# A change to a kernel

A Trainium2 kernel in raw Bass. Each change is traced through the code before it is run; then its result is given, and at the end why.

## The inputs

From the reference program:

~~~python
D_MODEL = 1024
BATCH = 1
SEQ = 512
DEPTH = 2
GRID_W = 64
CTX_LEN = 256
N_MIXERS = 2
NORM_EPS = 1e-6
DN_QK_HEADS = 8
DN_V_HEADS = 16
DN_HEAD_K = 128
DN_HEAD_V = 128
DN_KEY_DIM = DN_QK_HEADS * DN_HEAD_K
DN_VAL_DIM = DN_V_HEADS * DN_HEAD_V
DN_CONV_DIM = 2 * DN_KEY_DIM + DN_VAL_DIM
DN_CONV_K = 5
DN_CHUNK = 64
DN_IN_DIM = DN_CONV_DIM + DN_VAL_DIM + 4 * DN_V_HEADS
DT_MIN = 0.001
DT_MAX = 0.1
ATT_Q_HEADS = 8
ATT_KV_HEADS = 2
ATT_HEAD_DIM = 128
ATT_Q_DIM = ATT_Q_HEADS * ATT_HEAD_DIM
ATT_KV_DIM = ATT_KV_HEADS * ATT_HEAD_DIM
ATT_IN_DIM = ATT_Q_DIM + 2 * ATT_KV_DIM + ATT_Q_DIM
ATT_BLOCK = 128
ROPE_THETA = 10000.0
N_DN_LAYERS = (DEPTH + N_MIXERS - 1) // N_MIXERS
N_ATT_LAYERS = DEPTH // N_MIXERS
F32 = jnp.float32
DEPTH_2 = 1
N_MEM = 256
MAX_POS_OFFSET = 1024
BLOCK = 128
RMS_EPS = 1e-6
NEG_INF = -1e30
MLA_HEADS = 8
MLA_NOPE = 64
MLA_ROPE = 32
MLA_V = 64
MLA_QK_DIM = MLA_NOPE + MLA_ROPE
MLA_Q_RANK = 384
MLA_KV_RANK = 256
DIL_GROUPS = 3
def setup_inputs(seed=0):
    out = dict(first_inputs(seed))
    for name, value in second_inputs(seed + 1).items():
        if name != "x":
            out[name + "_2"] = value
    return out
def setup_inputs(seed=0):
    import zlib
    import numpy as np
    out = dict(_drawn_inputs(seed))
    spreads = {}
    factors = {'norm_g': 6.398,
     'dn_o_norm_g': 8.0,
     'att_q_norm_g': 8.0,
     'att_k_norm_g': 8.0,
     'mla_q_norm_2': 3.714,
     'g_mem_2': 3.301,
     'conv_b_2': 6.98}
    for name, (base, spread) in spreads.items():
        noise = np.random.default_rng([zlib.crc32(name.encode()), seed]).standard_normal(out[name].shape)
        drawn = base * np.exp(spread * noise) if base else spread * noise
        out[name] = __import__('jax').numpy.asarray(drawn.astype(out[name].dtype))
    for name, factor in factors.items():
        out[name] = (out[name] * factor).astype(out[name].dtype)
    return out
~~~

## The kernel

This version passes the check below. Parts that the changes do not touch are left out, as marked.

~~~python
import math
from contextlib import ExitStack
import numpy as np
import concourse.bass as bass
from concourse import mybir
F32 = mybir.dt.float32
I32 = mybir.dt.int32
ALU = mybir.AluOpType
ACT = mybir.ActivationFunctionType
AX = mybir.AxisListType.X
MUL, ADD, SUB = ALU.mult, ALU.add, ALU.subtract
LN_SET = "natural_log_exp_and_others"
T_ALL, T_CTX, T_LAT = 768, 256, 512
EPS = 1e-6
class Queue:
    def __init__(self, new_sem, name):
        self.new_sem, self.name, self.part = new_sem, name, 0
        self.ops, self.met = [], {}
        self.sem, self.count = new_sem(name + "0"), 0
        self.last = None
    def wait(self, *toks):
        for tok in toks:
            if tok is None:
                continue
            if isinstance(tok, list):
                self.wait(*tok)
                continue
            sem, value = tok
            if self.met.get(id(sem), 0) < value:
                self.met[id(sem)] = value
                self.ops.append(lambda e, s=sem, v=value: e.wait_ge(s, v))
    def do(self, make, *toks, chain=True):
        if self.count >= 30000:
            self.wait(self.last)
            self.part += 1
            self.sem, self.count = self.new_sem(f"{self.name}{self.part}"), 0
        self.wait(*toks)
        if chain:
            self.wait(self.last)
        self.count += 1
        self.ops.append(lambda e, m=make, s=self.sem: m(e).then_inc(s, 1))
        self.last = (self.sem, self.count)
        return self.last
    def quiet(self, make):
        self.ops.append(lambda e, m=make: m(e))
    def dma(self, sem, dst, src, *toks):
        self.wait(*toks)
        sem.count += 16
        self.ops.append(lambda e, d=dst, s=src, h=sem.sem: e.dma_start(d, s).then_inc(h, 16))
        return (sem.sem, sem.count)
    def play(self, e):
        for op in self.ops:
            op(e)
class _Dma:
    def __init__(self, sem):
        self.sem, self.count = sem, 0
def bc(ap, axis, shape):
    return ap.unsqueeze(axis).to_broadcast(shape)
CONST = {}
NCONST = 0
# ... lines 61 to 68 left out
    def put(name, value):
        a[:, slice(*CONST[name])] = value
# ... lines 71 to 99 left out
def axial_tables():
    t = np.arange(512)
    row, col = (t // 64).astype(np.float32), (t % 64).astype(np.float32)
    inv = np.float32(10000.0) ** (-np.arange(0, 64, 2, dtype=np.float32) / np.float32(64))
    ang = np.zeros((128, 512), np.float32)
    for m in range(128):
        ang[m] = (row if m < 64 else col) * inv[m % 32]
    return np.concatenate([np.cos(ang), np.sin(ang)], 1).astype(np.float32)
NEG = -1e30
def bias_tables():
# ... lines 110 to 113 left out
    def table(slope, dist, valid, dilation):
        out.append(np.where(valid, -slope * (dist * dilation).astype(np.float32), np.float32(NEG)))
    for h in range(4):
        table(slopes[3 * h], r + 128 - c, c >= r, 1)
# ... lines 118 to 120 left out
    for h in range(4):
        table(slopes[3 * h + 2], r - c, (r >= c) & (r // 32 == c // 32), 16)
    out.append(np.zeros((128, 384)))
    out.append(np.where(r >= c, np.float32(0), np.float32(NEG)))
    return np.concatenate(out, 1).astype(np.float32)
VECS = {}
NVEC = 0
# ... lines 128 to 132 left out
def program(nc, D, stop=None):
    ctx = ExitStack()
    with ctx:
        def new_sem(name):
            return ctx.enter_context(nc.semaphore(name))
        WORDS = 53200
        arena = ctx.enter_context(nc.sbuf_tensor("arena", [128, WORDS], F32))
        ps = ctx.enter_context(nc.psum_tensor("ps", [128, 8, 512], F32))
        psf = ps[:, :, :].rearrange("p b n -> p (b n)")
        top = [0]
        def take(n):
            a = top[0]
            top[0] += n
            assert top[0] <= WORDS, top[0]
            return arena[:, a:a + n]
        pe, dve, act, pool, sp = (Queue(new_sem, n) for n in ("pe", "dve", "act", "pool", "sp"))
        def dsem(name):
            return _Dma(new_sem(name))
        def mm(out, lhsT, rhs, start, stop):
            pe.quiet(lambda e: e.matmul(out, lhsT, rhs, start=start, stop=stop))
        def mmt(out, lhsT, rhs, start, stop):
            return pe.do(lambda e: e.matmul(out, lhsT, rhs, start=start, stop=stop), chain=False)
        def tr(out, src, n=128):
            pe.quiet(lambda e: e.transpose(out, src, ident[0:n, 0:n]))
        def trt(out, src, n=128):
            return pe.do(lambda e: e.transpose(out, src, ident[0:n, 0:n]), chain=False)
        def vtt(out, a, b, op, *toks):
            return dve.do(lambda e: e.tensor_tensor(out, a, b, op), *toks)
        def vts(out, a, s1, s2, op0, op1, *toks):
            if op1 is None:
                return dve.do(lambda e: e.tensor_scalar(out, a, s1, s2, op0), *toks)
            return dve.do(lambda e: e.tensor_scalar(out, a, s1, s2, op0, op1), *toks)
        def vstt(out, a, s, b, op0, op1, *toks):
            return dve.do(lambda e: e.scalar_tensor_tensor(out, a, s, b, op0, op1), *toks)
        def vcopy(out, a, *toks):
            return dve.do(lambda e: e.tensor_copy(out, a), *toks)
        def ptt(out, a, b, op, *toks):
            return pool.do(lambda e: e.tensor_tensor(out, a, b, op), *toks)
        def aact(out, a, func, *toks, bias=None, scale=None, accum=None):
            kw = {}
            if bias is not None:
                kw["bias"] = bias
            if scale is not None:
                kw["scale"] = scale
            if accum is not None:
                kw["accum_out"] = accum
            return act.do(lambda e: e.activation(out, a, func, **kw), *toks)
        def acopy(out, a, *toks, scale=None):
            return aact(out, a, ACT.Copy, *toks, scale=scale)
        def table(name):
            act.quiet(lambda e: e.preload_act_table_set(name))
        def finish_block():
            block = ctx.enter_context(nc.Block())
            @block.tensor
            def _(e):
                pe.play(e)
            @block.vector
            def _(e):
                dve.play(e)
            @block.scalar
            def _(e):
                act.play(e)
            @block.gpsimd
            def _(e):
                pool.play(e)
            @block.sync
            def _(e):
                sp.play(e)
        cst = take(NCONST)
        vec = take(NVEC)
        def K(name, a=0, b=None):
            lo, hi = CONST[name]
            return cst[:, lo + a:hi if b is None else lo + b]
        def V(name, a=0, b=None):
            lo, hi = VECS[name]
            return vec[:, lo + a:hi if b is None else lo + b]
# ... lines 209 to 213 left out
        RING, SLOT = 2, 4096
# ... lines 215 to 217 left out
        def wload(*parts):
            i = ring_at[0] % len(ring)
            ring_at[0] += 1
            tok, at = None, 0
            for src in parts:
                n = src.shape[1]
                tok = sp.dma(ring_sem[i], ring[i][:, at:at + n], src, ring_free[i])
                at += n
            return i, ring[i], tok
# ... lines 227 to 241 left out
        bank_free = [None] * 8
        def modulation(layer):
# ... lines 244 to 263 left out
            vts(ga, m[:, 8:16, :], 1.0, None, ADD, None)
            t_mod.append(vtt(ga, ga, bc(V("norm_g", layer * 8, layer * 8 + 8), 2, [128, 8, 2]), MUL))
        modulation(0)
        table(LN_SET)
        def modv(layer, c, v):
            return mod[:, layer * 48 + 2 * c + v:layer * 48 + 2 * c + v + 1]
        def gAv(layer, c, v):
            return gA[:, layer * 16 + 2 * c + v:layer * 16 + 2 * c + v + 1]
        SEGS = [(256, 512, 0), (0, 256, 1)]
        def mean_square(src, n, width, banks, sq, ready, rstd, free, div):
            t = None
            wide = width > 512
            sqt = [None] * len(sq)
            for k in range(n):
                s = sq[k % len(sq)]
                t_sq = aact(s[:, 0:width], src(k), ACT.Square, ready, sqt[k % len(sq)])
                pe.wait(t_sq, free)
                if wide:
                    mm(psf[:, banks * 512:banks * 512 + 512], ones, s[:, 0:512], k == 0, k == n - 1)
# ... lines 283 to 291 left out
        def modulate(layer, out, between=None):
            t_r, _ = mean_square(lambda k: hT[:, k * T_ALL:(k + 1) * T_ALL], 8, T_ALL, 3, sq,
                                 [t_h, t_mod, bank_free[3], bank_free[4]], rstd, None, 1024.0)
            if between:
                between()
            t = None
            for k in range(8):
                o = out[:, k * T_ALL:(k + 1) * T_ALL]
                vtt(o, hT[:, k * T_ALL:(k + 1) * T_ALL], rstd, MUL, t_r, t_mod[layer])
                for a, n, v in SEGS:
                    t = vts(o[:, a:a + n], o[:, a:a + n], gAv(layer, k, v), modv(layer, k, v), MUL, ADD)
            return t
# ... lines 304 to 322 left out
        bank_free[0] = t
# ... lines 324 to 339 left out
        for d in range(2):
            mm(ps[:, 1, d * 96:d * 96 + 96].rearrange("p (c h) -> p c h", c=6),
               K("tri", d * 128, d * 128 + 128), gv[:, d], True, True)
            mm(ps[:, 1, 192 + d * 96:192 + d * 96 + 96].rearrange("p (c h) -> p c h", c=6),
               K("strict", d * 128, d * 128 + 128), gv[:, d], True, True)
        t = mmt(ps[:, 2, 0:192], ones, gt, True, True)
        def dch(x):
            return x.rearrange("p (c d h) -> p d c h", c=6, d=2)
        for d in range(2):
            aact(dch(eg)[:, d], ps[:, 1, d * 96:d * 96 + 96].rearrange("p (c h) -> p c h", c=6), ACT.Exp, t)
            aact(dch(kdec)[:, d], ps[:, 1, 192 + d * 96:192 + d * 96 + 96].rearrange("p (c h) -> p c h", c=6),
                 ACT.Exp)
        t = aact(gl, ps[:, 2, 0:192], ACT.Exp)
        bank_free[1] = bank_free[2] = t
        t_small = vts(neg_eg, eg, -1.0, None, MUL, None, t)
        top[0] = mark_a
        def cols(x, c, d, h0, n=2):
            a = c * 32 + d * 16 + h0
            return x[:, a:a + n]
        qT = [take(T_ALL) for _ in range(2)]
        kT = [take(T_ALL) for _ in range(2)]
        kN = [take(T_ALL) for _ in range(2)]
        vN = [take(2 * T_ALL) for _ in range(2)]
        zg = take(2 * T_ALL)
        onorm = take(128)
        t_on = act.dma(s_small, onorm, D["o_norm_g"].partition_broadcast(128), t_small)
        Yf = take(6 * 512)
        PT = take(6 * 512)
        S = take(512)
        rr, vn, vd, qs = (take(512) for _ in range(4))
        oF, oB = take(6 * 256), take(6 * 256)
        mark_s = top[0]
        raw = [take(774), take(774)]
        cv = [take(770) for _ in range(4)]
        sqA = take(T_ALL)
        rsA = take(T_ALL)
        end_p = top[0]
        top[0] = mark_s
        slots = [[take(512) for _ in range(5)] for _ in range(3)]
        top[0] = max(top[0], end_p)
        def u4(x):
            return x.rearrange("p (d h s) -> p d h s", d=2, h=2)
        prev = {}
        def project(j):
            par = j % 2
            i, w, t_w = wload(D["w_dn"][j])
            wv = w.rearrange("p (k m) -> p k m", k=8)
            for r in raw:
                pool.do(lambda e, r=r: e.memset(r[:, 0:2], 0.0), prev.get("slots"))
                pool.do(lambda e, r=r: e.memset(r[:, 258:260], 0.0))
                t_pad = pool.do(lambda e, r=r: e.memset(r[:, 772:774], 0.0))
            t_c, t_s, t_qk = [None] * 4, [None] * 4, [None] * 2
            dst = [qT[par], kT[par]]
            def tile_(n, b):
                pe.wait(t_w, bank_free[b], bank_free[b + 1], t_u)
                for k in range(8):
                    mm(ps[:, b, :], wv[:, k, n * 128:n * 128 + 128],
                       uT[:, k * T_ALL + 256:(k + 1) * T_ALL], k == 0, k == 7)
                    t = (mmt if k == 7 else mm)(ps[:, b + 1, 0:256], wv[:, k, n * 128:n * 128 + 128],
                                                uT[:, k * T_ALL:k * T_ALL + 256], k == 0, k == 7)
                    if k == 3:
                        yield
                r = raw[n % 2]
                acopy(r[:, 260:772], ps[:, b, :], t, prev.get(("raw", n % 2)), prev.get("slots"))
                t = acopy(r[:, 2:258], ps[:, b + 1, 0:256])
                bank_free[b] = bank_free[b + 1] = t
                cw = V("conv", 5 * (4 * j + n), 5 * (4 * j + n) + 5)
                vts(cv[n], r[:, 0:770], cw[:, 0:1], None, MUL, None, t, t_pad, prev.get("cv"))
                for q in range(1, 5):
                    t = vstt(cv[n], r[:, q:q + 770], cw[:, q:q + 1], cv[n], MUL, ADD)
                prev[("raw", n % 2)] = t_c[n] = t
                yield
            def norm(n):
                x = dst[n]
                t = vtt(sqA, x, x, MUL, t_s[n], prev.get("sqA"))
                pe.wait(t, bank_free[2], bank_free[3])
                mm(ps[:, 2, :], ones, sqA[:, 0:512], True, True)
                t = mmt(ps[:, 3, 0:256], ones, sqA[:, 512:768], True, True)
                prev["sqA"] = t
                t = aact(rsA, psf[:, 1024:1024 + T_ALL], ACT.Ln, t, prev.get("rsA"), bias=eps)
# ... lines 420 to 424 left out
                t_qk[n] = prev["rsA"] = vtt(x, x, rsA, MUL, t)
            yield from tile_(0, 0)
            yield from tile_(1, 2)
            for n in range(2):
                aact(dst[n][:, 0:256], cv[n][:, 0:256], ACT.Silu, t_c[n], prev.get(("qk", par)))
                t_s[n] = aact(dst[n][:, 256:768], cv[n][:, 258:770], ACT.Silu)
            table(LN_SET)
            yield from tile_(2, 0)
            norm(0)
            yield
            yield from tile_(3, 0)
            ring_free[i] = bank_free[0]
            norm(1)
            yield
            for n in (2, 3):
                aact(cv[n][:, 0:256], cv[n][:, 0:256], ACT.Silu, t_c[n])
                t_s[n] = aact(cv[n][:, 258:770], cv[n][:, 258:770], ACT.Silu)
            table(LN_SET)
            vv = vN[par].rearrange("p (c h e) -> p c h e", c=6, h=2)
            t_v = []
            for h in range(2):
                src = cv[2 + h]
                b = 2 * h
                pe.wait(t_s[2 + h], bank_free[b], bank_free[b + 1])
                for c in range(6):
                    a = c * 128 + (2 if c >= 2 else 0)
                    t = (trt if c == 5 else tr)(ps[:, b + c // 4, (c % 4) * 128:(c % 4) * 128 + 128],
                                                src[:, a:a + 128])
                t = vcopy(vv[:, :, h, :], psf[:, b * 512:b * 512 + T_ALL].rearrange("p (c e) -> p c e", c=6),
                          t, prev.get(("vN", par)))
                bank_free[b] = bank_free[b + 1] = t
                t_v.append(t)
            pe.wait(t_qk[1], bank_free[0], bank_free[1], prev.get(("kN", par)))
            for c in range(6):
                t = (trt if c == 5 else tr)(ps[:, c // 4, (c % 4) * 128:(c % 4) * 128 + 128],
                                            kT[par][:, c * 128:c * 128 + 128])
            t = acopy(kN[par], psf[:, 0:T_ALL], t, prev.get(("kN", par)))
            bank_free[0] = bank_free[1] = t
            prev["cv"] = t_v[1]
            prev["p_done"] = [t_v[1], t, t_qk[1]]
            return_[0] = (t_qk, t, t_v, None)
        def project_z(j, made):
            i, w, t_w = wload(D["w_z"][j])
            wv = w[:, 0:2048].rearrange("p (k m) -> p k m", k=8)
            for c in range(6):
                b = (c // 2) % 2
                if c % 2 == 0:
                    pe.wait(t_w, bank_free[b])
                for k in range(8):
                    t = (mmt if k == 7 else mm)(ps[:, b, (c % 2) * 256:(c % 2) * 256 + 256],
                                                uT[:, k * T_ALL + c * 128:k * T_ALL + c * 128 + 128],
                                                wv[:, k, :], k == 0, k == 7)
                    if k == 3:
                        yield
                if c % 2:
                    bank_free[b] = t_z = aact(zg[:, (c // 2) * 512:(c // 2) * 512 + 512], ps[:, b, :], ACT.Silu,
                                              t, prev.get("zg"))
                    table(LN_SET)
                yield
            ring_free[i] = t
            made[0] = pool.do(lambda e: e.tensor_tensor(
                zg.rearrange("p (c n) -> p c n", n=128), zg.rearrange("p (c n) -> p c n", n=128),
                bc(onorm, 1, [128, 12, 128]), MUL), t_z, t_on)
        return_ = [None]
        def invert(j, c, slot, made, out):
            par = j % 2
            t_qk = made[0]
            T1, KB, AT, Y, X = slots[slot]
            NB, Q = KB, T1
            b0, b1 = 2 + 2 * slot, 3 + 2 * slot
            h0 = 2 * j
            gsl = gt.rearrange("p (c d h) -> p c d h", c=6, d=2)[:, c, :, h0:h0 + 2]
            t = pool.do(lambda e: e.tensor_tensor(
                u4(X), bc(K("strict").rearrange("p (d s) -> p d s", d=2), 2, [128, 2, 2, 128]),
                bc(gsl, 3, [128, 2, 2, 128]), MUL), t_g, made[0], prev.get("p_done"), prev.get(("slot", slot)))
            pe.wait(t, bank_free[b0])
            for u in range(4):
                t = (mmt if u == 3 else mm)(ps[:, b0, u * 128:u * 128 + 128], X[:, u * 128:u * 128 + 128],
                                            K("tri", (u // 2) * 128, (u // 2) * 128 + 128), True, True)
            t_e = aact(T1, ps[:, b0, :], ACT.Exp, t, prev.get("p_done"), prev.get(("slot", slot)))
            yield
            kc, qc = kT[par][:, c * 128:c * 128 + 128], qT[par][:, c * 128:c * 128 + 128]
            pe.wait(t_qk, bank_free[b1])
            mm(ps[:, b1, 0:128], kc, kc, True, True)
            t = mmt(ps[:, b1, 128:256], kc, qc, True, True)
            for u in range(4):
                bcol = cols(beta, c, u // 2, h0 + u % 2, 1)
                t_kb = acopy(KB[:, u * 128:u * 128 + 128], ps[:, b1, 0:128], t, t_small, scale=bcol)
            vtt(u4(T1), u4(T1), bc(K("tri").rearrange("p (d s) -> p d s", d=2), 2, [128, 2, 2, 128]), MUL, t_e)
            t_at = vtt(AT, T1, KB, MUL, t_kb)
            o = PT[:, c * 512:c * 512 + 512].rearrange("p (u s) -> p u s", u=4)
            t_pt = vtt(o, T1.rearrange("p (u s) -> p u s", u=4), bc(ps[:, b1, 128:256], 1, [128, 4, 128]),
                       MUL, prev.get("Yf"))
            bank_free[b1] = t_pt
            yield
            def blocks(lv, *toks):
                m = K("mask", lv * 256, lv * 256 + 256).rearrange("p (d s) -> p d s", d=2)
                return pool.do(lambda e: e.tensor_tensor(u4(NB), u4(AT), bc(m, 2, [128, 2, 2, 128]), MUL),
                               *toks)
            def un(x, u):
                return x[:, u * 128:u * 128 + 128]
            identB = bc(ident, 1, [128, 4, 128])
            def v4(x):
                return x.rearrange("p (u s) -> p u s", u=4)
            t = blocks(0, t_at)
            t_y = vtt(v4(Y), v4(NB), identB, ADD, t)
            t_nb = blocks(1, t_y)
            t_x = None
            for lv in range(1, 7):
                pe.wait(t_y, bank_free[b0])
                for u in range(4):
                    t = (trt if u == 3 else tr)(ps[:, b0, u * 128:u * 128 + 128], un(Y, u))
                t_x = acopy(X, ps[:, b0, :], t)
                bank_free[b0] = t_x
                yield
                pe.wait(t_x, t_nb, bank_free[b1])
                for u in range(4):
                    t = (mmt if u == 3 else mm)(ps[:, b1, u * 128:u * 128 + 128], un(NB, u), un(X, u),
                                                True, True)
                t_p = t
                t_q = vtt(v4(Q), ps[:, b1, :].rearrange("p (u s) -> p u s", u=4), identB, ADD, t_p)
                bank_free[b1] = t_q
                if lv < 6:
                    t_nb = blocks(lv + 1, t_p)
                yield
                pe.wait(t_q, bank_free[b0])
                for u in range(4):
                    t = (mmt if u == 3 else mm)(ps[:, b0, u * 128:u * 128 + 128], un(Q, u), un(Y, u),
                                                True, True)
                t_y = acopy(Y if lv < 6 else Yf[:, c * 512:c * 512 + 512], ps[:, b0, :], t,
                            prev.get("Yf") if lv == 6 else None)
                bank_free[b0] = t_y
                yield
            prev[("slot", slot)] = [t_y, t]
            out[c] = [t_y, t_pt]
        def scan(j, made, inv, z_made):
            par = j % 2
            t_qk, t_k, t_v, _ = made
            h0 = 2 * j
            t_S = pool.do(lambda e: e.memset(S, 0.0), prev.get("S"))
            vv = vN[par].rearrange("p (c h e) -> p c h e", c=6, h=2)
            order = list(zip([0, 1, 2, 3, 4, 5], [1, 0, 5, 4, 3, 2]))
            t_vd = t_su = None
            for step, cc in enumerate(order):
                pe.wait(t_S, t_qk, bank_free[4], bank_free[5], inv[cc[0]], inv[cc[1]])
                for d in range(2):
                    c = cc[d]
                    t = (mmt if d else mm)(ps[:, 4, d * 256:d * 256 + 256], kT[par][:, c * 128:c * 128 + 128],
                                           S[:, d * 256:d * 256 + 256], True, True)
                t_ks = t
                for d in range(2):
                    c = cc[d]
                    t = (mmt if d else mm)(ps[:, 5, d * 256:d * 256 + 256], qT[par][:, c * 128:c * 128 + 128],
                                           S[:, d * 256:d * 256 + 256], True, True)
                t_qs = t
                for u in range(4):
                    c = cc[u // 2]
                    t = vstt(rr[:, u * 128:u * 128 + 128], ps[:, 4, u * 128:u * 128 + 128],
                             cols(neg_eg, c, u // 2, h0 + u % 2, 1), vv[:, c, u % 2, :], MUL, ADD,
                             t_ks, t_v, t_small)
                t_r = bank_free[4] = t
                for u in range(4):
                    c = cc[u // 2]
                    t = acopy(qs[:, u * 128:u * 128 + 128], ps[:, 5, u * 128:u * 128 + 128], t_qs,
                              prev.get("qs"), scale=cols(eg, c, u // 2, h0 + u % 2, 1))
                t_q = bank_free[5] = t
                yield
                pe.wait(t_r, bank_free[6])
                for u in range(4):
                    c = cc[u // 2]
                    t = (mmt if u == 3 else mm)(ps[:, 6, u * 128:u * 128 + 128],
                                                Yf[:, c * 512 + u * 128:c * 512 + u * 128 + 128],
                                                rr[:, u * 128:u * 128 + 128], True, True)
                for d in range(2):
                    x = vn.rearrange("p (d h e) -> p d h e", d=2, h=2)[:, d]
                    t_vn = vtt(x, ps[:, 6, d * 256:d * 256 + 256].rearrange("p (h e) -> p h e", h=2),
                               bc(cols(beta, cc[d], d, h0), 2, [128, 2, 128]), MUL, t, prev.get("vn"))
                bank_free[6] = t_vn
                for d in range(2):
                    x = vd.rearrange("p (d h e) -> p d h e", d=2, h=2)[:, d]
                    y = vn.rearrange("p (d h e) -> p d h e", d=2, h=2)[:, d]
                    t_vd = vtt(x, y, bc(cols(kdec, cc[d], d, h0), 2, [128, 2, 128]), MUL, prev.get("vd"))
                yield
                pe.wait(t_vd, t_k, bank_free[7])
                for d in range(2):
                    c = cc[d]
                    t = (mmt if d else mm)(ps[:, 7, d * 256:d * 256 + 256], kN[par][:, c * 128:c * 128 + 128],
                                           vd[:, d * 256:d * 256 + 256], True, True)
                t_su = prev["vd"] = t
                pe.wait(t_vn, bank_free[6])
                for u in range(4):
                    c = cc[u // 2]
                    t = (mmt if u == 3 else mm)(ps[:, 6, u * 128:u * 128 + 128],
                                                PT[:, c * 512 + u * 128:c * 512 + u * 128 + 128],
                                                vn[:, u * 128:u * 128 + 128], True, True)
                t_o = prev["vn"] = t
                for u in range(4):
                    c = cc[u // 2]
                    x = S[:, u * 128:u * 128 + 128]
                    t_S = vstt(x, x, cols(gl, c, u // 2, h0 + u % 2, 1), ps[:, 7, u * 128:u * 128 + 128],
                               MUL, ADD, t_su)
                bank_free[7] = t_S
                vtt(oF[:, cc[0] * 256:cc[0] * 256 + 256], ps[:, 6, 0:256], qs[:, 0:256], ADD, t_o, t_q,
                    prev.get("oF"))
                t = vtt(oB[:, cc[1] * 256:cc[1] * 256 + 256], ps[:, 6, 256:512], qs[:, 256:512], ADD)
                bank_free[6] = prev["qs"] = t
                yield
            prev["S"] = [t_S, t_su]
            prev[("qk", par)] = prev[("kN", par)] = prev[("vN", par)] = [t_su, t_r, t_qs]
            prev["Yf"] = [t_o]
            t_sum = t
            t = vtt(oF, oF, oB, ADD)
            t = aact(oB, oF, ACT.Square, t)
            o3 = oF.rearrange("p (c e) -> p c e", e=128)
            t = dve.do(lambda e: e.tensor_reduce(rr[:, 0:12], oB.rearrange("p (c e) -> p c e", e=128), AX, ADD),
                       t)
            aact(rr[:, 0:12], rr[:, 0:12], ACT.Ln, t, bias=eps, scale=1.0 / 128)
            t = aact(rr[:, 0:12], rr[:, 0:12], ACT.Exp, scale=-0.5)
            yield
            vtt(o3, o3, bc(rr[:, 0:12], 2, [128, 12, 128]), MUL, t)
            t = vtt(oF, oF, zg, MUL, z_made[0])
            prev["zg"] = t
            pe.wait(t, bank_free[4], bank_free[5], bank_free[6])
            for h in range(2):
                for c in range(6):
                    n = h * 6 + c
                    t = (trt if n == 11 else tr)(ps[:, 4 + n // 4, (n % 4) * 128:(n % 4) * 128 + 128],
                                                 oF[:, c * 256 + h * 128:c * 256 + h * 128 + 128])
            prev["oF"] = t
            yield
            t = acopy(oB[:, 0:1536], psf[:, 2048:2048 + 1536], t)
            bank_free[4] = bank_free[5] = bank_free[6] = t
            s_y[0] = act.dma(sem_y, D["scratch"][j], oB, t)
            prev["oF"] = [prev["oF"], s_y[0]]
        sem_y, s_y = dsem("s_y"), [None]
        def run(*gens):
            gens = list(gens)
            while gens:
                for g in list(gens):
                    try:
                        next(g)
                    except StopIteration:
                        gens.remove(g)
        def pipeline(jobs, extra, n=3):
            jobs, live, free = list(jobs), [], list(range(n))
            extra = list(extra)
            while jobs or live or extra:
                while jobs and free:
                    slot = free.pop(0)
                    live.append((slot, jobs.pop(0)(slot)))
                for pair in list(live):
                    try:
                        next(pair[1])
                    except StopIteration:
                        live.remove(pair)
                        free.append(pair[0])
                for g in list(extra):
                    try:
                        next(g)
                    except StopIteration:
                        extra.remove(g)
        run(project(0))
        made = return_[0]
        for j in range(8):
            inv, z_made = {}, [None]
            pipeline([lambda s, c=c: invert(j, c, s, made, inv) for c in range(6)], [project_z(j, z_made)])
            prev["slots"] = [prev[("slot", s)] for s in range(3)]
            if j < 7:
                run(scan(j, made, inv, z_made), project(j + 1))
                made = return_[0]
            else:
                run(scan(j, made, inv, z_made))
        if stop == "A":
            act.wait(s_y[0])
            finish_block()
            return
        def everything():
            return [q.last for q in (pe, dve, act, pool) if q.last is not None]
        top[0] = mark_0
        start = everything() + [s_y[0], t_on]
        ring.append(take(SLOT))
        ring_sem.append(dsem("ring2"))
        ring_free.append(start)
        hT = take(8 * T_ALL)
        mark_b = top[0]
        yT = take(16 * T_ALL)
        t_h = sp.dma(s_h, hT, D["xT"], start)
        t_y = act.dma(sem_y, yT.rearrange("p (j n) -> p j n", j=8), D["scratch"].rearrange("j p n -> p j n"),
                      start)
        def out_product(slabs, tiles_in_slab, nk, src, width, use, ready, first=0):
            n = 0
            for parts in slabs:
                i, w, t_w = wload(*parts)
                m = tiles_in_slab
                for x in range(m):
                    b = first + 2 * (n % 2) if width > 512 else first + n % 4
                    pe.wait(t_w, ready, bank_free[b], bank_free[b + 1] if width > 512 else None)
                    for k in range(nk):
                        lhsT = w[:, (k * m + x) * 128:(k * m + x) * 128 + 128]
                        if width > 512:
                            s = src(k)
                            mm(ps[:, b, :], lhsT, s[:, 256:768], k == 0, k == nk - 1)
                            t = (mmt if k == nk - 1 else mm)(ps[:, b + 1, 0:256], lhsT, s[:, 0:256],
                                                             k == 0, k == nk - 1)
                        else:
# ... lines 730 to 738 left out
        def add_gated(layer, width):
            def use(n, b, t):
                o = hT[:, n * T_ALL:(n + 1) * T_ALL]
                r = vstt(o[:, 256:768], ps[:, b, :], modv(layer, 16 + n, 0), o[:, 256:768], MUL, ADD, t, t_h)
                if width > 512:
                    r = vstt(o[:, 0:256], ps[:, b + 1, 0:256], modv(layer, 16 + n, 1), o[:, 0:256], MUL, ADD)
                return r
            return use
# ... lines 747 to 759 left out
        bank_free[3] = bank_free[4] = everything()
# ... lines 761 to 772 left out
        def rope(x, perm, cos, sin, b, ready, p0=0, p1=128):
            np_ = 128 if p1 == 128 else 96
            pe.wait(ready, bank_free[b])
            t = mmt(ps[0:np_, b, :], perm, x[0:np_], True, True)
            t = vtt(sqb[p0:p1, 0:512], ps[p0:p1, b, :], sin, MUL, t, t_ax, everything())
            bank_free[b] = t
            vtt(x[p0:p1], x[p0:p1], cos, MUL)
            return vtt(x[p0:p1], x[p0:p1], sqb[p0:p1, 0:512], ADD)
        def norm_fm(x, width, g, b, ready, div=128.0):
            t = aact(sqb[:, 0:width], x, ACT.Square, ready, everything())
            pe.wait(t, bank_free[b], bank_free[b + 1])
            t = mmt(ps[:, b, :], ones, sqb[:, 0:512], True, True)
            if width > 512:
                t = mmt(ps[:, b + 1, 0:width - 512], ones, sqb[:, 512:width], True, True)
            t = aact(rsb[:, 0:width], psf[:, b * 512:b * 512 + width], ACT.Ln, t, bias=eps, scale=1.0 / div)
            bank_free[b] = bank_free[b + 1] = t
            t = aact(rsb[:, 0:width], rsb[:, 0:width], ACT.Exp, scale=-0.5)
            return vstt(x, x, g, rsb[:, 0:width], MUL, MUL, t)
        def lat(k):
            return uT[:, k * T_ALL + 256:(k + 1) * T_ALL]
        t_q = [None] * 8
        def use_q(n, b, t):
            x = qT4[:, n * 512:(n + 1) * 512]
            r = acopy(x, ps[:, b, :], t, start)
            t_q[n] = norm_fm(x, 512, V("qn_g"), 4, r)
            t_q[n] = rope(x, K("perm"), ax[:, 0:512], ax[:, 512:1024], 6, t_q[n])
            return r
# ... lines 800 to 821 left out
        def use_z(n, b, t):
            return aact(zT[:, n * 512:(n + 1) * 512], ps[:, b, :], ACT.Silu, t, start)
# ... lines 824 to 827 left out
        PL = [take(T_ALL) for _ in range(3)]
# ... lines 829 to 832 left out
        def rows(lane, width, scores, ready, scale, dst, bias=None, keep=None):
            b = 2 * lane
            P = PL[lane][:, 0:width]
            sm = small[:, lane * 8:lane * 8 + 8]
            nm, den = sm[:, 1:2], sm[:, 2:3]
            if keep is not None:
                nm, den = keep
            pe.wait(ready, bank_free[b], bank_free[b + 1])
            t = scores(b)
            src = psf[:, b * 512:b * 512 + width]
            if bias is not None:
                vstt(P, src, scale, bias, MUL, ADD, t, lane_last[lane])
                src, es = P, 1.0
            else:
                es = scale
            dve.do(lambda e, o=sm[:, 0:1], s=src: e.reduce_max(o, s, AX), t, lane_last[lane])
            t = vts(nm, sm[:, 0:1], -es, None, MUL, None)
            t = aact(P, src, ACT.Exp, t, lane_last[lane], bias=nm, scale=es, accum=den)
            bank_free[b] = bank_free[b + 1] = t
            yield
            dve.do(lambda e, o=sm[:, 3:4], s=den: e.reciprocal(o, s), t)
            t = vts(P, P, sm[:, 3:4], None, MUL, None)
# ... lines 855 to 860 left out
            t = acopy(out, psf[:, b * 512:b * 512 + width].rearrange("p (c q) -> p c q", q=128), t, toks)
            bank_free[b] = bank_free[b + 1] = lane_last[lane] = t
            done[0] = t
            yield
        done = [None]
        def lanes(units):
            at, live, free = 0, [], [0, 1, 2]
            pending = []
            while at < len(units) or live or pending:
                while free and at < len(units) and not (pending and len(pending) > 1):
                    kind, f = units[at]
                    at += 1
                    if kind == "f":
                        pending.append((f, [u for u in live]))
                        continue
                    lane = free.pop(0)
                    live.append([lane, f(lane)])
                for u in list(live):
                    try:
                        next(u[1])
                    except StopIteration:
                        live.remove(u)
                        free.append(u[0])
                while pending and not any(any(u is x for x in live) for u in pending[0][1]):
                    pending.pop(0)[0]()
        units = []
        t_yv = [None]
        for h in range(8):
# ... lines 889 to 891 left out
            for q4 in range(4):
                def unit(lane, h=h, kv=kv, q4=q4, PTh=PTh, toks=toks):
                    def scores(b):
                        q = qT4[:, h * 512 + q4 * 128:h * 512 + q4 * 128 + 128]
                        mm(ps[:, b, :], q, kT2[:, kv * T_ALL:kv * T_ALL + 512], True, True)
                        return mmt(ps[:, b + 1, 0:256], q, kT2[:, kv * T_ALL + 512:kv * T_ALL + 768], True, True)
                    def go():
                        yield from rows(lane, T_ALL, scores, [t_q[h], t_k], 128.0 ** -0.5,
                                        lambda: (PTh[:, :, q4 * 128:q4 * 128 + 128], t_pt[h % 2]))
                        toks[q4] = done[0]
                    return go()
                units.append(("u", unit))
            def pv(h=h, kv=kv, PTh=PTh, toks=toks):
                b = 6 + h % 2
                pe.wait(list(toks.values()), t_v, bank_free[b])
                for c in range(6):
                    t = (mmt if c == 5 else mm)(ps[:, b, :], vN2[:, c * 256 + kv * 128:c * 256 + kv * 128 + 128],
                                                PTh[:, c, :], c == 0, c == 5)
                t_pt[h % 2] = t
                z = zT[:, h * 512:(h + 1) * 512]
                bank_free[b] = t_yv[0] = vtt(z, ps[:, b, :], z, MUL, t, t_z)
            units.append(("f", pv))
        lanes(units)
        t_h = out_product([[D["att_out"][n]] for n in range(2)], 4, 8, lambda k: zT[:, k * 512:(k + 1) * 512],
# ... lines 916 to 918 left out
        X = take(8 * 512)
        hn = take(8 * 512)
        r5, sq5 = take(512), [take(512), take(512)]
        t_r, _ = mean_square(lambda k: hT[:, k * T_ALL + 256:(k + 1) * T_ALL], 8, 512, 4, sq5, [t_h] + start,
                             r5, bank_free[4], 1024.0)
# ... lines 924 to 933 left out
        def norm_to(out, src, n, g, div, ready):
            t, _ = mean_square(lambda k: src[:, k * 512:(k + 1) * 512], n, 512, 4, sq5,
                               [ready] + everything(), r5, bank_free[4], div)
            bank_free[4] = everything()
            for k in range(n):
                t2 = vstt(out[:, k * 512:(k + 1) * 512], src[:, k * 512:(k + 1) * 512], g[:, k:k + 1], r5,
                          MUL, MUL, t)
            return t2
        t_hn = norm_to(hn, X, 8, V("pre_mix"), 1024.0, t_x)
        def hk(k):
            return hn[:, k * 512:(k + 1) * 512]
# ... lines 945 to 953 left out
        TWO_PI = 2.0 * math.pi
        MAGIC = 12582912.0
# ... lines 956 to 963 left out
        PI = 3.1415925
# ... lines 965 to 986 left out
        def into(buf, func=None):
            def use(n, b, t):
                return acopy(buf[:, n * 512:(n + 1) * 512], ps[:, b, :], t, start)
            return use
# ... lines 991 to 998 left out
        bank_free[5] = t
# ... lines 1000 to 1005 left out
        for h in range(8):
# ... lines 1007 to 1012 left out
            t = bank_free[b] = acopy(x[0:96], ps[0:96, b, :], t, start)
            t_qh.append(rope(x, perm96, cosT[64:96], sinT[64:96], 5 + h % 2, t, 64, 96))
        ring_free[i] = [pe.last]
        i, w, t_w = wload(D["w_uk"], D["w_uv"])
        t_kh = []
        for h in range(0, 8, 2):
# ... lines 1019 to 1024 left out
            t = bank_free[b] = acopy(km[0:64, (h + 1) * 512:(h + 2) * 512], ps[64:128, b, :], t)
            t_kh.append(t)
        for c in range(4):
            pe.wait(bank_free[c])
# ... lines 1029 to 1033 left out
        def lane_buffers(width, pt):
            nonlocal_["PL"] = None
            start = everything()
            PL[:] = [take(width) for _ in range(3)]
            PTs[:] = [take(pt) for _ in range(2)]
            t_pt[0] = t_pt[1] = start
            lane_last[:] = [start] * 3
# ... lines 1041 to 1046 left out
        for h in range(8):
            PTh = PTs[h % 2].rearrange("p (c q) -> p c q", c=4)
            toks = {}
            for q4 in range(4):
                def unit(lane, h=h, q4=q4, PTh=PTh, toks=toks):
                    n = 128 * (q4 + 1)
                    def scores(b):
                        return mmt(ps[:, b, 0:n], qm[0:96, h * 512 + q4 * 128:h * 512 + q4 * 128 + 128],
                                   km[0:96, h * 512:h * 512 + n], True, True)
                    def go():
                        yield from rows(lane, n, scores, [t_qh[h], t_kh[h // 2], t_kk, t_wide], 96.0 ** -0.5,
                                        lambda: (PTh[:, 0:q4 + 1, q4 * 128:q4 * 128 + 128], t_pt[h % 2]),
                                        bias=wide[:, 512 - n:512])
                        toks[q4] = done[0]
                    return go()
                units.append(("u", unit))
            def pv(h=h, PTh=PTh, toks=toks):
                b, p = 6 + (h // 2) % 2, 64 * (h % 2)
                pe.wait(list(toks.values()), t_vm, bank_free[b])
                for c in range(4):
                    t = (mmt if c == 3 else mm)(ps[p:p + 64, b, c * 128:512],
                                                vm[:, c * 512 + h * 64:c * 512 + h * 64 + 64],
                                                PTh[:, c, c * 128:512], c == 0, c == 3)
                t_pt[h % 2] = t
                if h % 2:
                    bank_free[b] = t_ym[0] = vcopy(y_mla[:, (h // 2) * 512:(h // 2 + 1) * 512], ps[:, b, :], t)
            units.append(("f", pv))
        t_ym = [None]
        lanes(units)
# ... lines 1076 to 1084 left out
        O = take(12 * 512)
        NM, DEN, LSE = take(48), take(48), take(48)
# ... lines 1087 to 1090 left out
        def natural(x, g):
            if g == 0:
                return x.rearrange("p (r l) -> p r l", r=4)
            if g == 1:
                return x.rearrange("p (l r) -> p r l", r=4)
            return x.rearrange("p (l m f) -> p m f l", m=4, f=4)
# ... lines 1097 to 1101 left out
        for g in range(3):
# ... lines 1103 to 1125 left out
            for h in range(4):
                PTh = PTs[h % 2].rearrange("p (q c) -> p q c", c=256)
                toks = {}
                for q4 in range(4):
                    def unit(lane, h=h, q4=q4, PTh=PTh, toks=toks, g=g):
                        two = g == 0 and q4 > 0
                        n = 256 if two else 128
                        k0 = h * 512 + (q4 - two) * 128
# ... lines 1134 to 1138 left out
                        def scores(b):
                            return mmt(ps[:, b, 0:n], qd[:, h * 512 + q4 * 128:h * 512 + q4 * 128 + 128],
                                       kd[:, k0:k0 + n], True, True)
                        def go():
                            yield from rows(lane, n, scores, [t_dq, t_dk, t_tab], 128.0 ** -0.5,
                                            lambda: (PTh[:, q4, 0:n].rearrange("p (c q) -> p c q", q=128),
                                                     t_pt[h % 2]),
                                            bias=bias, keep=(NM[:, idx:idx + 1], DEN[:, idx:idx + 1]))
                            toks[q4] = done[0]
                        return go()
                    units.append(("u", unit))
                def pv(h=h, PTh=PTh, toks=toks, g=g):
                    b = 6 + h % 2
                    pe.wait(list(toks.values()), t_dv, bank_free[b])
                    for q4 in range(4):
                        two = g == 0 and q4 > 0
# ... lines 1155 to 1170 left out
        LB = [take(512) for _ in range(3)]
# ... lines 1172 to 1221 left out
        bank_free[4] = t
# ... lines 1223 to 1226 left out
        def use_ke(n, b, t):
            return acopy(ke[:, n * 256:(n + 1) * 256], ps[:, b, 0:256], t)
# ... lines 1229 to 1238 left out
        for h in range(4):
            PTh = PTs[h % 2].rearrange("p (c q) -> p c q", c=2)
            toks = {}
            for q4 in range(4):
                def unit(lane, h=h, q4=q4, PTh=PTh, toks=toks):
                    def scores(b):
                        return mmt(ps[:, b, 0:256], qe[:, h * 512 + q4 * 128:h * 512 + q4 * 128 + 128],
                                   ke[:, h * 256:(h + 1) * 256], True, True)
                    def go():
                        yield from rows(lane, 256, scores, [t_mq, t_ke], 128.0 ** -0.5,
                                        lambda: (PTh[:, :, q4 * 128:q4 * 128 + 128], t_pt[h % 2]))
                        toks[q4] = done[0]
                    return go()
                units.append(("u", unit))
            def pv(h=h, PTh=PTh, toks=toks):
                b = 6 + h % 2
                pe.wait(list(toks.values()), t_ve, bank_free[b])
                for c in range(2):
                    t = (mmt if c == 1 else mm)(ps[:, b, :], ve[:, c * 512 + h * 128:c * 512 + h * 128 + 128],
                                                PTh[:, c, :], c == 0, c == 1)
                t_pt[h % 2] = t
                bank_free[b] = t_ye[0] = vcopy(y_mem[:, h * 512:(h + 1) * 512], ps[:, b, :], t)
# ... lines 1261 to 1270 left out
        M = take(8 * 512)
# ... lines 1272 to 1303 left out
        R = hn
# ... lines 1305 to 1314 left out
        A = take(22 * 512)
# ... lines 1316 to 1354 left out
def _tiles(w, width):
    k, n = w.shape
    v = w.reshape(k // 128, 128, n // width, width).transpose(2, 1, 0, 3)
    return np.ascontiguousarray(v).reshape(n // width, 128, k // 128 * width)
def _cols(v):
    return v.reshape(-1, 128).T
def _feat(x):
    t, f = x.shape
    return np.ascontiguousarray(x.T.reshape(f // 128, 128, t).transpose(1, 0, 2)).reshape(128, -1)
def layout(a):
    D = {}
# ... lines 1366 to 1423 left out
_SCRATCH = (8, 128, 1536)
def kernel(**inputs):
# ... lines 1426 to 1429 left out
    D = {n: nc.dram_tensor(f"in_{n}", a.shape, mybir.dt.from_np(a.dtype), kind="ExternalInput").ap()
         for n, a in arrays.items()}
    D["scratch"] = nc.dram_tensor("scratch", _SCRATCH, F32, kind="Internal").ap()
    D["out"] = nc.dram_tensor("out_y", (128, 4096), F32, kind="ExternalOutput").ap()
# ... lines 1434 to 1438 left out
~~~

## The check

Each version is built for the chip and then run in the instruction-level simulator with its race detector on. The run must end, and the outputs must be finite and agree with the reference within bounds. A version can fail by a data race, a semaphore race, a deadlock, NaN or inf, wrong values, a read of memory that it has not written, or a refusal by the build. The simulator fills memory that was never written with NaN and refuses most reads of bytes that still belong to an earlier tile.

## Change 1, to the kernel above

~~~diff
--- before.py
+++ after.py
@@ -375,7 +375,8 @@
         rsA = take(T_ALL)
         end_p = top[0]
         top[0] = mark_s
-        slots = [[take(512) for _ in range(5)] for _ in range(3)]
+        LANES = 4
+        slots = [[take(512) for _ in range(5)] for _ in range(LANES)]
         top[0] = max(top[0], end_p)
         def u4(x):
             return x.rearrange("p (d h s) -> p d h s", d=2, h=2)
@@ -467,7 +468,7 @@
             i, w, t_w = wload(D["w_z"][j])
             wv = w[:, 0:2048].rearrange("p (k m) -> p k m", k=8)
             for c in range(6):
-                b = (c // 2) % 2
+                b = 4 + (c // 2) % 2
                 if c % 2 == 0:
                     pe.wait(t_w, bank_free[b])
                 for k in range(8):
@@ -491,7 +492,7 @@
             t_qk = made[0]
             T1, KB, AT, Y, X = slots[slot]
             NB, Q = KB, T1
-            b0, b1 = 2 + 2 * slot, 3 + 2 * slot
+            b0 = b1 = slot
             h0 = 2 * j
             gsl = gt.rearrange("p (c d h) -> p c d h", c=6, d=2)[:, c, :, h0:h0 + 2]
             t = pool.do(lambda e: e.tensor_tensor(
@@ -502,6 +503,7 @@
                 t = (mmt if u == 3 else mm)(ps[:, b0, u * 128:u * 128 + 128], X[:, u * 128:u * 128 + 128],
                                             K("tri", (u // 2) * 128, (u // 2) * 128 + 128), True, True)
             t_e = aact(T1, ps[:, b0, :], ACT.Exp, t, prev.get("p_done"), prev.get(("slot", slot)))
+            bank_free[b0] = t_e
             yield
             kc, qc = kT[par][:, c * 128:c * 128 + 128], qT[par][:, c * 128:c * 128 + 128]
             pe.wait(t_qk, bank_free[b1])
@@ -566,6 +568,8 @@
             order = list(zip([0, 1, 2, 3, 4, 5], [1, 0, 5, 4, 3, 2]))
             t_vd = t_su = None
             for step, cc in enumerate(order):
+                while cc[0] not in inv or cc[1] not in inv:
+                    yield
                 pe.wait(t_S, t_qk, bank_free[4], bank_free[5], inv[cc[0]], inv[cc[1]])
                 for d in range(2):
                     c = cc[d]
@@ -665,35 +669,43 @@
                         next(g)
                     except StopIteration:
                         gens.remove(g)
-        def pipeline(jobs, extra, n=3):
-            jobs, live, free = list(jobs), [], list(range(n))
-            extra = list(extra)
-            while jobs or live or extra:
-                while jobs and free:
-                    slot = free.pop(0)
-                    live.append((slot, jobs.pop(0)(slot)))
-                for pair in list(live):
-                    try:
-                        next(pair[1])
-                    except StopIteration:
-                        live.remove(pair)
-                        free.append(pair[0])
-                for g in list(extra):
-                    try:
-                        next(g)
-                    except StopIteration:
-                        extra.remove(g)
+        def turn(g, n=1):
+            for _ in range(n):
+                try:
+                    next(g)
+                except StopIteration:
+                    return False
+            return True
         run(project(0))
         made = return_[0]
         for j in range(8):
             inv, z_made = {}, [None]
-            pipeline([lambda s, c=c: invert(j, c, s, made, inv) for c in range(6)], [project_z(j, z_made)])
-            prev["slots"] = [prev[("slot", s)] for s in range(3)]
-            if j < 7:
-                run(scan(j, made, inv, z_made), project(j + 1))
-                made = return_[0]
-            else:
-                run(scan(j, made, inv, z_made))
+            chunks, live, free = [0, 1, 2, 5, 3, 4], [], list(range(LANES))
+            z, sc_ = project_z(j, z_made), scan(j, made, inv, z_made)
+            z_on, scan_on, count = True, False, 0
+            while chunks or live:
+                if chunks and free and count % 3 == 0:
+                    lane = free.pop(0)
+                    live.append((lane, invert(j, chunks.pop(0), lane, made, inv)))
+                for lane, g in list(live):
+                    if not turn(g):
+                        live.remove((lane, g))
+                        free.append(lane)
+                if z_on and count % 2 == 0:
+                    z_on = turn(z)
+                if not z_on and 0 in inv and 1 in inv:
+                    scan_on = turn(sc_) or True
+                count += 1
+            while z_on:
+                z_on = turn(z)
+            prev["slots"] = [prev[("slot", s)] for s in range(LANES)]
+            more = True
+            p = project(j + 1) if j < 7 else iter(())
+            p_on = True
+            while more or p_on:
+                more = more and turn(sc_)
+                p_on = p_on and turn(p)
+            made = return_[0]
         if stop == "A":
             act.wait(s_y[0])
             finish_block()
~~~

### Trace

1. Hunks in order.
 - `LANES = 4`: `slots` grows from 3 to 4 sets of five 512-word buffers, starting at `mark_s`.
 - `project_z`: PSUM banks move from 0/1 to 4/5.
 - `invert`: `b0 = b1 = slot`, so banks 0 to 3, one per lane instead of two.
 - `invert`: `bank_free[b0] = t_e` is added after the first Exp.
 - `scan`: it yields until both chunks of a step are in `inv`.
 - `pipeline` is removed and `turn` added. The job loop staggers inversions, z and scan, then drains scan beside `project(j + 1)`.

2. Space. Four slots take 4·5·512 = 10240 words, against 7680 before and 2·774 + 4·770 + 2·768 = 6164 for the project buffers. `max(top[0], end_p)` now yields `mark_s` + 10240, a growth of 2560 words (10 KiB per partition). From `mark_a` to `mark_s` the takes are 4608 (q, k, kN) + 3072 + 1536 + 128 + 6144 + 512 + 2048 + 3072 = 21120. Together that is 31360 above `mark_a`, which leaves 21840 words of 53200 below it. Seen below it are the ring (8192), probably `uT` (6144), the constants, the vectors, and small 192-word tables. `hT` is taken again in the next phase and reloaded from `D["xT"]`, which suggests that its space is reused in this phase and adds nothing below `mark_a`. The full sum depends on omitted lines, so it cannot be formed exactly; the visible parts leave a few thousand words.

3. Can one bank serve both roles in `invert`? Lane 0, bank 0:
 - PE writes four 128-column products, and ACT reads them into T1 (`t_e`).
 - The next PE group does `pe.wait(t_qk, bank_free[b1])`. Without the added line it would see an old token; now it sees `t_e`. The overwrite is ordered.
 - PE writes columns 0:256. ACT reads 0:128 in four copies ending at `t_kb`, and DVE reads 128:256 for `t_pt`. These are two engines on one bank, so a collision is possible if they overlap. `t_at = vtt(AT, T1, KB, MUL, t_kb)` precedes `t_pt` on DVE with chaining, so ACT is finished.
 - `bank_free[b1] = t_pt`, and the level-1 transposes wait on `bank_free[b0]`, the same entry.

4. Levels, first, middle and last.
 - lv=1: PE transposes Y; ACT copies to X (`t_x`); PE waits `t_x`, `t_nb` and the bank, then writes NB·X. DVE reads it (`t_q`), PE waits `t_q` and writes Q·Y, ACT reads it (`t_y`), and the next transpose waits `t_y`. Every write has the preceding reader's token.
 - lv=3 repeats this; `blocks(4, t_p)` overwrites NB only after PE has read it, since `t_p` is attached to the last of the in-order matmuls.
 - lv=6 writes `Yf` under `prev.get("Yf")` and leaves `bank_free[b0] = t_y`.
 - Each product has start and stop both True, so no accumulation group spans a reuse. The single-bank chain is sound.

5. Lane reuse. `invert` has 1 + 1 + 18 = 20 yields, thus finishes on its 21st turn. Starts are at counts 0, 3, 6, 9 on lanes 0 to 3, for chunks 0, 1, 2, 5. Lane 0 ends at count 20 and restarts at 21 with chunk 3; lane 1 ends at 23 and restarts at 24 with chunk 4. The new X write waits `prev[("slot", slot)] = [t_y, t]`. T1 waits it too. KB follows a PE token issued later than the old PE reads of NB; AT follows `t_kb`, and its last pool reader was awaited by PE through `t_nb`. Y's DVE write follows the new AT and pool steps. No stale reader remains.

6. Does `prev[("slot", s)] for s in range(LANES)` exist for s = 3? Lane 3 is popped at count 9 because lanes 0 to 2 are still busy, so its key is set by chunk 5.

7. z banks. `project_z` has 12 yields and finishes on turn 13, at count 24. It yields after k=3 in the middle of an accumulation. Could another group start in bank 4 or 5 there, clearing its written-bits? Inversions are on 0 to 3, and scan needs `not z_on`, so nobody else is there. The second half of each bank starts a group after the first half has ended; the Trainium skill's PSUM page says the start clears bits, not data, so the first half survives. From the second job on, the first use waits `bank_free[4]` and `[5]`, set to the previous scan's final copy.

8. Scan begins around count 24, with `inv` holding 0 and 1. Steps are (0,1), (1,0), (2,5), (3,4), (4,3), (5,2). Chunk 2 ends at 26 and chunk 5 at 29; chunks 3 and 4 end at 41 and 44. Could a step use `inv[3]` early? The new `while cc[0] not in inv or cc[1] not in inv` parks it. Scan reads PT and Yf slices of finished chunks through `inv` tokens that PE waits. The remaining inversions write the slices of their own chunks, which are disjoint from those. DVE's PT reads are none; the scan scratch S, rr, vn, vd, qs is not in `slots`.

9. Bank sharing between scan and inversion: 4 to 7 against 0 to 3, disjoint. `project(j + 1)` uses 0 to 3 and starts only after all inversions are emitted; `tile_` waits `bank_free[b]` and `[b + 1]`, now the lanes' last ACT reads.

10. Project buffers over slots. The memsets and the raw copies wait `prev["slots"]`, holding four pairs. Each cv write waits the ACT copy, and sqA and rsA follow through the chain. Back again, inversions wait `prev["p_done"]`. Lane 3 begins 7680 words in, beyond the 6164 of the project buffers, so its overlap there is none. For its first use the setup temporaries are in omitted lines, but X waits `t_g` and `p_done`, which come after the setup.

11. Deadlock? Every token waited on belongs to an instruction emitted earlier, including `ring_free`. The emission order is therefore a valid execution order, so no cycle can form. In Python, `while z_on` is already finished, scan's parked loop ends once `live` is empty, and the last loop ends when both `more` and `p_on` are False. `iter(())` ends at once for j=7.

12. Parity and generator state. `scan` binds the current `made` before `project(j + 1)` replaces `return_[0]`. `zg` is rewritten only under `prev["zg"]`, set at scan's end, before the next z. Scan j is fully drained before inversion j+1, so `prev["Yf"]` is current. z and the scan's gate multiply order through `z_made[0]`, filled at count 24.

13. Activation tables. Each Silu in z is followed by `table(LN_SET)` with no yield between, so interleaved Exp calls find their set. Scan's Ln and Exp tail is also emitted without a yield between them.

14. Weighing. No fault was found. The riskiest new access is the PE overwrite of bank `slot` by `kc, kc` after the Exp read; `bank_free[b0] = t_e` with the following `pe.wait` closes it. The remaining doubt is the arena total behind omitted takes. The forecast is that the version passes.

Verdict before the run: it passes the check (chance of passing: 88 in 100).

### Result

The version passed the check.

## Why change 1 passed

A near version failed with a data race:

~~~text
PsumBankConflict: PSUM bank conflict (core 0): Activation READ(ps) and the earlier PE WRITE(ps) both use PSUM bank 0, partitions 0-31, and nothing orders them: the earlier instruction is PE instruction #309 and engine Activation is only synchronized with PE instructions through #303.
Prior Instruction I-411 :  PE Matmult out=[dt.float32@ps_set+128:[[4096, 128], [1, 128]]] in=[dt.float32@arena_set+18898:[[53200, 128], [1, 128]], dt.float32@arena_set+20434:[[53200, 128], [1, 128]]] start_tensor_calc=True stop_tensor_calc=True tile_size=(128, 128) tile_position=(0, 0)  update:S[pe0]++1
[cut]
~~~

From that version to this one:

~~~diff
--- before.py
+++ after.py
@@ -504,4 +504,5 @@
                                             K("tri", (u // 2) * 128, (u // 2) * 128 + 128), True, True)
             t_e = aact(T1, ps[:, b0, :], ACT.Exp, t, prev.get("p_done"), prev.get(("slot", slot)))
+            bank_free[b0] = t_e
             yield
             kc, qc = kT[par][:, c * 128:c * 128 + 128], qT[par][:, c * 128:c * 128 + 128]
~~~

The weakest place is the single bank per lane. With `b0 = b1 = slot`, PE writes the four decay products into the bank, ACT reads them by `t_e = aact(T1, ps[:, b0, :], ACT.Exp, t, ...)`, and PE then writes `kc, kc` and `kc, qc` into the same bank. That second group waits only on `t_qk` and `bank_free[b1]`. The line `bank_free[b0] = t_e` makes this wait cover the Exp.

The near version lacks that line. Its message names a PE write to `ps_set+128` in bank 0, with operands 1536 words apart, the distance from `qT[0]` to `kT[0]`. This fits `mmt(ps[:, b1, 128:256], kc, qc, True, True)`. The ACT reader is printed only as `READ(ps)` and is likely the Exp: ACT is synchronized through PE #303, while the write is #309.

The rule comes from the message and the Trainium skill's PSUM page: two engines need an order per bank and quadrant, whatever the columns. Before the change, `b0, b1 = 2 + 2 * slot, 3 + 2 * slot` kept the groups in different banks.

Later uses are ordered too: `t_at` waits on `t_kb` and precedes `t_pt` on the chained DVE queue, then `bank_free[b1] = t_pt`, `t_x`, `t_q` and `t_y` pass the bank on.

On a chip. No chip run of this version is shown, and a pass in the simulator leaves that open.

The trace in hindsight. The forecast was right. Step 3 decided it: it found the PE overwrite after the Exp and the token that orders it, which is the near version's fault. Recounted: 20 yields per inversion, ends at counts 20, 23, 26, 29, 41 and 44, z ending on turn 13 at count 24, and 31360 words above `mark_a`. Step 2 guessed at the region below `mark_a`, and step 10 rested on left-out setup lines. The pass settles both for the simulator. The near message also helps with space: if 18898 is `qT[0]`, the phase tops out at 50258 of 53200 words.

To carry over. When two PSUM roles are merged into one bank, check that every read by another engine between two PE groups is covered by a token that the next group waits on, its own or one that follows it (as `t_pt` follows `t_kb` here), including reads that needed none while the groups had separate banks.
